# A change to a kernel

A Trainium2 kernel in raw Bass. Each change is traced through the code before it is run; then its result is given, and at the end why.

## The inputs

From the reference program:

~~~python
D_MODEL = 2048
BATCH = 1
SEQ = 256
DEPTH = 1
HEAD_DIM = 128
MOBA_HEADS = 8
MOBA_WIDTH = MOBA_HEADS * HEAD_DIM
MOBA_BLOCK = 256
MOBA_TOPK = 3
MOBA_Q_CHUNK = 16
DN_HEADS = 8
DN_WIDTH = DN_HEADS * HEAD_DIM
DN_CONV = 4
DN_CHUNK = 64
NORM_EPS = 1e-6
IN_SPLITS = (MOBA_WIDTH, MOBA_WIDTH, MOBA_WIDTH, MOBA_WIDTH,
             3 * DN_WIDTH, DN_WIDTH,
             DN_HEADS, DN_HEADS,
             D_MODEL, D_MODEL)
IN_WIDTH = sum(IN_SPLITS)
kernel_name = "moba_gated_deltanet_hybrid"
_drawn_inputs = setup_inputs
def setup_inputs(seed: int = 0) -> dict:
    key = jax.random.key(seed)
    ks = jax.random.split(key, 12)
    f32 = jnp.float32
    nrm = lambda k, shape, scale: jax.random.normal(k, shape, f32) * scale
    x = jax.random.normal(ks[0], (BATCH, SEQ, D_MODEL), f32)
    norm_gain = 1.0 + nrm(ks[1], (DEPTH, D_MODEL), 0.02)
    w_in = nrm(ks[2], (DEPTH, D_MODEL, IN_WIDTH), D_MODEL ** -0.5)
    conv_w = nrm(ks[3], (DEPTH, DN_CONV, 3 * DN_WIDTH), DN_CONV ** -0.5)
    a_log = jnp.log(jax.random.uniform(ks[4], (DEPTH, DN_HEADS), f32, 1.0, 16.0))
    dt = jnp.exp(jax.random.uniform(ks[5], (DEPTH, DN_HEADS), f32, math.log(1e-3), math.log(1e-1)))
    dt_bias = dt + jnp.log(-jnp.expm1(-dt))
    dn_norm_gain = 1.0 + nrm(ks[6], (DEPTH, HEAD_DIM), 0.02)
    w_branch_a = nrm(ks[7], (DEPTH, MOBA_WIDTH, D_MODEL), MOBA_WIDTH ** -0.5)
    w_branch_b = nrm(ks[8], (DEPTH, DN_WIDTH, D_MODEL), DN_WIDTH ** -0.5)
    w_out = nrm(ks[9], (DEPTH, D_MODEL, D_MODEL), D_MODEL ** -0.5)
    final_norm_gain = 1.0 + nrm(ks[10], (D_MODEL,), 0.02)
    return {"x": x, "norm_gain": norm_gain, "w_in": w_in, "conv_w": conv_w,
            "a_log": a_log, "dt_bias": dt_bias, "dn_norm_gain": dn_norm_gain,
            "w_branch_a": w_branch_a, "w_branch_b": w_branch_b, "w_out": w_out,
            "final_norm_gain": final_norm_gain}
def setup_inputs(seed=0):
    import zlib
    import numpy as np
    out = dict(_drawn_inputs(seed))
    spreads = {}
    factors = {'norm_gain': 4.98, 'dn_norm_gain': 8.0, 'final_norm_gain': 2.866}
    for name, (base, spread) in spreads.items():
        noise = np.random.default_rng([zlib.crc32(name.encode()), seed]).standard_normal(out[name].shape)
        drawn = base * np.exp(spread * noise) if base else spread * noise
        out[name] = __import__('jax').numpy.asarray(drawn.astype(out[name].dtype))
    for name, factor in factors.items():
        out[name] = (out[name] * factor).astype(out[name].dtype)
    return out
~~~

## The kernel

This version passes the check below. Parts that the changes do not touch are left out, as marked.

~~~python
from contextlib import ExitStack
import concourse.bass as bass
from concourse import mybir
ALU = mybir.AluOpType
ACT = mybir.ActivationFunctionType
# ... lines 6 to 11 stand in the diff
KT = D // P
H = 8
W = H * P
CH = 512
# ... lines 16 to 20 left out
NC = D // CH
RING = 4
UK = 2
UNITS = 3 * KT // UK
SLOTS = 3 * KT
LEAD = 3
BU = H // UK
OU = KT // UK
FIRST_A = H * UNITS
FIRST_B = FIRST_A + NC * BU
FIRST_O = FIRST_B + NC * BU
LEVELS = 2
BS = 32
EPS = 1e-6
SCALE = float(P) ** -0.5
FAR = -1e30
C_CONV, C_CUM, C_BETA, C_REST, C_SLOPE, C_ALL = 0, 12, 14, 16, 17, 18
# ... lines 38 to 51 stand in the diff
    with ctx:
        def sb(name, shape, dt=F32):
            return ctx.enter_context(nc.sbuf_tensor(name, shape, dt))
        def sem(name):
            return ctx.enter_context(nc.semaphore(name))
# ... lines 57 to 59 left out
        xt_hi = sb("xt_hi", [P, KT, SEQ], F32R)
        xt_lo = sb("xt_lo", [P, KT, SEQ], F32R)
        ya_hi = sb("ya_hi", [P, H, SEQ], F32R)
        ya_lo = sb("ya_lo", [P, H, SEQ], F32R)
        yb_hi = sb("yb_hi", [P, H, SEQ], F32R)
        yb_lo = sb("yb_lo", [P, H, SEQ], F32R)
        wba_parts = yb_hi[:, 0:2, :].rearrange("p a n -> p (a n)").rearrange("p (k e n) -> p k e n", k=KT, e=2)
# ... lines 67 to 73 left out
        ident = sb("ident", [P, P])
# ... lines 75 to 94 left out
        sp = sb("sp", [P, 4, T, H])
# ... lines 96 to 100 left out
        conv = sb("conv", [P, 3, SEQ])
        convs = sb("convs", [P, 3 * SEQ])
        baT = convs[0:4 * H, 2 * SEQ:3 * SEQ]
# ... lines 104 to 134 left out
        yb = sb("yb", [P, T, P])
        mo_nat = sb("mo_nat", [P, T, CH])
        mo_z = sb("mo_z", [P, T, P])
        moT = sb("moT", [P, 2, SEQ])
        sm = sb("sm", [P, 3 * P])
        prob = sb("prob", [P, 3 * P])
# ... lines 141 to 146 stand in the diff
        dn_ps = ctx.enter_context(nc.psum_tensor("dn_ps", [P, 2 * CH], F32))
        mo_ps = ctx.enter_context(nc.psum_tensor("mo_ps", [P, 2 * CH], F32))
        A, B = dn_ps[:, 0:CH], dn_ps[:, CH:2 * CH]
        C, E = mo_ps[:, 0:CH], mo_ps[:, CH:2 * CH]
# ... lines 151 to 182 left out
        xs_set, sub_step, xc_ready = sem("xs_set"), sem("sub_step"), sem("xc_ready")
        xe_ready, xo_ready, xf_ready = sem("xe_ready"), sem("xo_ready"), sem("xf_ready")
        y_done, y_ready, xy_done = sem("y_done"), sem("y_ready"), sem("xy_done")
        y0_done, y0_ready, cross_done, r1_ready, y1_done, y1_ready, o_done = (sem(n) for n in (
# ... lines 187 to 200 stand in the diff
        gain_landed, sum_ready, f_squared = sem("gain_landed"), sem("sum_ready"), sem("f_squared")
        f_total, f_mean, fr_ready, f_gained = (sem(n) for n in (
            "f_total", "f_mean", "fr_ready", "f_gained"))
        last_gained, y_act, y_dve, stored, stored_act = (sem(n) for n in (
# ... lines 205 to 212 left out
        def x_bank(k):
            bank = pj[1][:, 0, :] if k == 1 else [A, B, C, E][k // 2 % 4]
            return bank[:, 0:SEQ] if k < 2 else bank[:, k % 2 * SEQ:(k % 2 + 1) * SEQ]
        def parts(number):
            spare = number - (FIRST_O + NC * OU - RING)
            if spare < 0:
                return w_hi[:, number % RING, :], w_lo[:, number % RING, :]
            cs = slice(spare % 2 * UK * CH, (spare % 2 + 1) * UK * CH)
            return tuple(m[:, :, :].rearrange("p h t -> p (h t)")[:, cs]
# ... lines 222 to 227 stand in the diff
                gate_col = OFF_GATE if first else sp.snap(h * CH + OFF_GATE)
                for j in range(UNITS):
                    slot = j % RING
                    if first and j < XU:
                        cs = slice(j * UK * P, (j + 1) * UK * P)
                        sp.dma_start(x_sb[:, :, cs], x[:, cs].rearrange("(t p) n -> p t n", p=P)
                                     ).then_inc(x_landed[j], 16)
                    used = None if first and j < RING else h * UNITS + j - RING + 1
# ... lines 236 to 241 stand in the diff
                        if j < UNITS // 3 * 2:
                            branch = 1 if j < UNITS // 3 else 0
                            dst = dst.rearrange("p (a n) -> p a n", a=4)
                            src = w_in[r, branch * 4 * W:(branch + 1) * 4 * W].rearrange(
                                "p (a w) -> p a w", a=4)[:, :, bass.ds(head_col, P)]
                        else:
# ... lines 248 to 253 stand in the diff
                        sp.dma_start(wba[:, :].rearrange("p (k n) -> p k n", k=KT),
                                     w_in[:, OFF_BETA:OFF_GATE].rearrange("(k p) n -> p k n", p=P)
                                     ).then_inc(wba_landed, 16)
                    if first and j == 6:
                        sp.dma_start(alog[:, :], a_log.rearrange("(a n) -> a n", a=1).to_broadcast([P, H])
                                     ).then_inc(small_landed, 16)
                        sp.dma_start(dtb[:, :], dt_bias.rearrange("(a n) -> a n", a=1).to_broadcast([P, H])
                                     ).then_inc(small_landed, 16)
                    if first and j == UNITS // 3 * 2:
                        sp.wait_ge(cum_turned, 1)
                        sp.dma_start(cum_rows.rearrange("t (h p) -> (t h) p", p=P), cumT[:, :]).then_inc(cum_stored, 16)
                    if not first and j == 2:
                        sp.wait_ge(cum_stored, 16)
                        sp.dma_start(cum_row[:, :, :], cum_rows[:, bass.ds(head_col, P)].rearrange("(a t) n -> a t n", a=1).to_broadcast([P, T, P])
                                     ).then_inc(cum_landed, 16)
                    if first and j == 8:
                        sp.dma_start(dn_gain[:, :], dn_norm_gain.rearrange("(a n) -> a n", a=1).to_broadcast([P, P])
                                     ).then_inc(gain_row_landed, 16)
            iteration(0, True)
            with sp.Fori(1, H) as h:
                iteration(h, False)
            def chunk(wmat, c, units, first_unit):
                col = c * CH if isinstance(c, int) else sp.snap(c * CH)
                for j in range(units):
                    slot = j % RING
                    sp.wait_ge(lo_ready, c * units + (first_unit + j - RING + 1))
                    for i in reversed(range(UK)):
# ... lines 281 to 288 stand in the diff
                chunk(w_out, c, OU, FIRST_O)
                if c == 0:
                    sp.wait_ge(merged, T * NC)
                    for j in range(NC):
                        sp.dma_start(gate[:, j, :, :], x[:, j * CH:(j + 1) * CH].rearrange("(t p) n -> p t n", p=P)
                                     ).then_inc(x_again[j], 16)
                    sp.wait_ge(mT_done, 2 * NC)
                    sp.dma_start(gate[:, NC:NC + NC // 2, :, :].rearrange("p c t n -> p (c t n)"),
# ... lines 297 to 299 left out
            for t, count, cs in ((0, 1, (0, n)), (0, 2, (n, D)), (1, 3, (CH, 2 * CH)), (1, 4, (2 * CH, n)), (1, 5, (n, D))):
                sp.wait_ge(y_dve, count)
                src = last[:, t:t + 1, :] if cs[0] == n else gate[:, cs[0] // CH:cs[1] // CH, t, :]
                sp.dma_start(out[t * P:(t + 1) * P, cs[0]:cs[1]].rearrange("p (c n) -> p c n", n=CH),
                             src).then_inc(stored, 16)
            sp.wait_ge(stored, 16 * 5)
            sp.wait_ge(stored_act, 16)
        @block.gpsimd
        def _(pool):
            pool.memset(ident[:, :], 0.0).then_inc(const_step, 1)
            pool.wait_ge(const_step, 1)
            pool.affine_select(out=ident[:, :], in_=ident[:, :], compare_op=ALU.not_equal, fill=1.0, base=0,
# ... lines 312 to 355 left out
            pool.tensor_tensor(blocks_half[:, :], ident[:, :], half[:, 2:3].to_broadcast([P, P]), ALU.mult).then_inc(const_step, 1)
            pool.tensor_tensor(diag[:, 0:64], ident[:, 0:64], ident[:, 64:128], ALU.add).then_inc(const_step, 1)
# ... lines 358 to 386 left out
            def head(h, first):
# ... lines 388 to 394 left out
                row = tabs[:, bass.ds(h, 1), :]
# ... lines 396 to 427 left out
            with pool.Fori(1, H) as h:
# ... lines 429 to 441 left out
        def _(pe):
            def keep_busy(n):
                for _ in range(n):
                    pe.transpose(pj[1][:, 1, 0:P], ident[:, :], ident[:, :])
# ... lines 446 to 448 left out
            pe.transpose(E[:, 0:KT], gains[:, :], ident[0:KT, 0:KT]).then_inc(cols_turned, 1)
            def turn_x(g):
# ... lines 451 to 455 left out
                for q in range(4):
                    k, t = 2 * g + q // 2, q % 2
                    mm = pe.transpose(x_bank(k)[:, t * P:(t + 1) * P], x_sb[:, t, k * P:(k + 1) * P], ident[:, :])
                mm.then_inc(x_turned, 1)
            def unit(slot, number, hi, lo, k0, bank, kt_all, free, between=None):
                pe.wait_ge(lo_ready, number + 1)
                for t in range(T):
                    if k0 == 0:
                        free(t)
                    for i in range(UK):
# ... lines 466 to 470 left out
                        mm = pe.matmul(bank[:, t, :], lo[:, k, tok], w_hi[:, slot, cs], start=False,
                                       stop=(k == kt_all - 1))
                    if t == T - 1:
                        mm.then_inc(unit_used, 1)
                    elif k == kt_all - 1:
                        mm.then_inc(tile0_done, 1)
                    if between is not None:
                        between(t)
            def first_unit():
# ... lines 480 to 482 left out
                for k in range(UK):
# ... lines 484 to 488 left out
                    for t in range(T):
# ... lines 490 to 493 left out
                        mm = pe.matmul(pj[0][:, t, :], xt_lo[:, k, tok], w_hi[:, 0, cs], start=False, stop=False)
                mm.then_inc(unit_used, 1)
                turn_x(2)
            def dn_step(s, h, first=False):
                if s == S_TURN:
                    pe.wait_ge(dn_nat_ready, T * h + T)
                    if not first:
                        pe.wait_ge(yb_ready, T * h)
                    for p in range(3):
                        for t in range(T):
                            mm = pe.transpose(dn_ps[:, (p * T + t) * P:(p * T + t + 1) * P],
                                              dn_nat[:, t, p * P:(p + 1) * P], ident[:, :])
                    mm.then_inc(dn_turned, 1)
                if first and s == S_DEC_FIRST:
                    pe.wait_ge(hs_ready, h + 1)
                    pe.wait_ge(cum_cols_ready, T)
                    pe.transpose(E[0:T * H, 2 * P:3 * P], cum_cols[:, :, :].rearrange("p t h -> p (t h)"), ident[:, :])
                    for t in range(T):
                        mm = pe.transpose(E[:, t * P:(t + 1) * P], hs[:, C_CUM + t:C_CUM + t + 1].to_broadcast([P, P]),
                                          ident[:, :])
                    mm.then_inc(dec_done, 1)
                if s == S_KK:
# ... lines 516 to 523 stand in the diff
                        pe.wait_ge(dsub_ready, 5)
                        pe.wait_ge(cum_turned, 1)
                    else:
                        pe.wait_ge(ya_ready, T * h)
                    for t in range(T):
                        mm = pe.transpose(E[:, t * P:(t + 1) * P], convs[:, t * P:(t + 1) * P], ident[:, :])
                    mm.then_inc(nat_done, 1)
                if s == S_XT:
                    pe.wait_ge(v_ready, (LEVELS + 1) * h + LEVELS)
                    pe.transpose(B[:, 0:P], v[:, :], ident[:, :]).then_inc(vT_done, 1)
# ... lines 534 to 543 left out
                if s == S_Y0:
                    pe.wait_ge(xf_ready, T * h + 1)
                    pe.matmul(A[:, 0:P], xf[:, 0, :], vb[:, 0, :], start=True, stop=True).then_inc(y0_done, 1)
                if s == S_R1:
# ... lines 548 to 550 left out
                if s == S_Y1:
                    pe.wait_ge(r1_ready, h + 1)
                    pe.wait_ge(xf_ready, T * h + T)
                    pe.matmul(A[:, P:2 * P], xf[:, 1, :], r1[:, :], start=True, stop=True).then_inc(y1_done, 1)
                if s == S_O:
# ... lines 556 to 567 stand in the diff
                    pe.wait_ge(vb_ready, T * h + T)
                    for p in range(2):
                        for t in range(T):
                            mm = pe.transpose(C[:, (p * T + t) * P:(p * T + t + 1) * P],
                                              mo_nat[:, t, p * P:(p + 1) * P], ident[:, :])
                    mm.then_inc(mo_turned, 1)
                if s == M_QK:
                    pe.wait_ge(moT_ready, h + 1)
                    pe.wait_ge(q_squared, T * h + T)
                    pe.matmul(E[:, 0:P], moT[:, 0, 0:P], moT[:, 1, 0:P], start=True, stop=True)
                    pe.matmul(E[:, P:3 * P], moT[:, 0, P:2 * P], moT[:, 1, :], start=True, stop=True).then_inc(qk_done, 1)
                if s == M_PT:
                    pe.wait_ge(prob_ready, T * h + T)
                    for i in range(3):
                        mm = pe.transpose(C[:, i * P:(i + 1) * P], prob[:, i * P:(i + 1) * P], ident[:, :])
                    mm.then_inc(pt_done, 1)
                if s == M_PV:
                    pe.wait_ge(pt_ready, h + 1)
                    v = [mo_nat[:, t, 2 * P:3 * P] for t in range(T)]
# ... lines 587 to 597 stand in the diff
                n = 2 * H
                for k in range(KT):
                    pe.matmul(E[0:2 * n, 0:SEQ], wba_parts[:, k, :, :].rearrange("p e n -> p (e n)"), xt_hi[:, k, :],
                              start=(k == 0), stop=False)
                    mm = pe.matmul(E[0:n, 0:SEQ], wba_parts[:, k, 0, :], xt_lo[:, k, :], start=False, stop=(k == KT - 1))
                mm.then_inc(ba_done, 1)
            def beta_decay_turned():
                pe.wait_ge(baT_ready, 1)
                n = 2 * H
                for t in range(T):
                    mm = pe.matmul(C[:, t * n:(t + 1) * n], baT[:, t * P:(t + 1) * P], fold[:, :], start=True, stop=True)
                mm.then_inc(ba_turned, 1)
            def cumulate():
# ... lines 611 to 614 left out
                pe.matmul(C[:, 64:64 + T * H], causal[:, :], g, start=True, stop=True)
                pe.matmul(C[:, 128:128 + T * H], ones[:, :], g, start=True, stop=True)
                pe.matmul(C[:, 192:192 + H], causal_flip[:, :], gl[:, 1, :], start=True, stop=True)
                pe.matmul(C[:, 256:256 + H], flip[:, :], beta[:, 1, :], start=True, stop=True).then_inc(cum_done, 1)
            def iteration(h, first):
                for j in range(1 if first else 0, UNITS):
# ... lines 621 to 634 left out
                    def between(t, j=j):
# ... lines 636 to 638 left out
                        if first and s == 5:
                            pe.wait_ge(taps_landed, 16)
                            pe.transpose(pj[1][:, 0, SEQ:SEQ + 96], rows[:, :], ident[0:96, 0:96]).then_inc(taps_turned, 1)
                        if not first:
                            dn_step(s + SLOTS, h - 1)
                        dn_step(s, h, first)
                        mo_step(s, h, first)
# ... lines 646 to 654 left out
            with pe.Fori(1, H) as h:
                iteration(h, False)
            def branch(c, hi, lo, first_unit, number, dn):
                for j in range(BU):
# ... lines 659 to 665 left out
                    def between(t, j=j):
                        dn_step(dn + T * j + t + SLOTS, H - 1)
                    if c == 0 and j == BU - 1:
                        pe.wait_ge(ya_lo_ready, H)
                    unit(j % RING, first_unit + c * BU + j, hi, lo, UK * j, pj[number % 2], H, free, between)
            for c in range(NC):
                branch(c, ya_hi, ya_lo, FIRST_A, c, 2 * BU * c)
            def turn_merged(c):
# ... lines 674 to 677 left out
                for half in range(2):
                    for q in range(4):
                        i, t = 2 * half + q // 2, q % 2
                        mm = pe.transpose(ps[:, (4 * half + q) * P:(4 * half + q + 1) * P],
                                          gate[:, NC + c, t, i * P:(i + 1) * P], ident[:, :])
                    mm.then_inc(mT_done, 1)
            for c in range(NC):
# ... lines 685 to 689 left out
                for j in range(BU):
                    if c == 0 and j == BU - 1:
                        pe.wait_ge(yb_lo_ready, H)
                    unit(j % RING, FIRST_B + c * BU + j, yb_hi, yb_lo, UK * j, pj[c % 2], H, free)
# ... lines 694 to 709 left out
            for t, units in ((0, range(RING)), (1, range(RING)), (0, range(RING, OU)), (1, range(RING, OU))):
                if units[0] == 0:
                    pe.wait_ge(sum_ready, T * (c - 2) + t + 1)
                tok = slice(t * P, (t + 1) * P)
                for unit_k in units:
# ... lines 715 to 718 left out
                    for i in range(UK):
# ... lines 720 to 723 left out
                        mm = pe.matmul(pj[c % 2][:, t, :], xt_lo[:, k, tok], hi[:, cs], start=False, stop=(k == KT - 1))
                    if t == T - 1:
                        mm.then_inc(unit_used, 1)
                    elif unit_k == OU - 1:
                        mm.then_inc(tile0_done, 1)
        @block.scalar
        def _(act):
            def split(slot, number, landed, first=False):
                act.wait_ge(w_landed[slot], landed - 16 if slot == 0 else landed)
                if not first:
                    act.wait_ge(unit_used, number - RING + 1)
                act.activation(w_hi[:, slot, :], w_raw[:, slot, :], ACT.Copy).then_inc(hi_ready, 1)
            act.wait_ge(ident_made, 1)
            act.activation(fr[:, 0, 0:1], ident[:, 0:1], ACT.Copy).then_inc(table_loaded, 1)
            act.wait_ge(cols_ready, 1)
            for g in range(XU):
                act.wait_ge(x_turned, g + 1)
                for k in (2 * g, 2 * g + 1):
                    act.activation(xt_hi[:, k, :], x_bank(k), ACT.Copy,
                                   scale=cols[:, 96 + k:97 + k]).then_inc(xt_hi_ready, 1)
                    if k == 0:
                        act.wait_ge(first_landed, 16)
                        act.activation(w_hi[:, 0, 0:CH], w_raw[:, 0, 0:CH], ACT.Copy).then_inc(first_hi, 1)
                    if k == 1:
                        act.wait_ge(w_landed[0], 16)
                        act.activation(w_hi[:, 0, CH:], w_raw[:, 0, CH:], ACT.Copy).then_inc(hi_ready, 1)
                if g > 0:
                    split(g % RING, g, (g // RING + 1) * 32, g < RING)
            def start_stats():
                act.wait_ge(wba_landed, 16)
                act.activation(wba_parts[:, :, 0, :], wba[:, :].rearrange("p (k n) -> p k n", k=KT),
                               ACT.Copy).then_inc(wba_hi_ready, 1)
                act.activation(gate[:, NC:NC + NC // 2, :, :].rearrange("p c t n -> p (c t n)"), x_sb[:, 0, :], ACT.Square,
                               accum_out=rx[:, 0:1]).then_inc(x_squared_act, 1)
            def tables():
                act.wait_ge(ba_done, 1)
                act.activation(baT[:, :], E[0:4 * H, 0:SEQ], ACT.Copy).then_inc(baT_ready, 1)
                act.wait_ge(rx_ready, 1)
                act.wait_ge(ba_turned, 1)
                for t in range(T):
                    act.activation(ba[:, t, :], C[:, t * 2 * H:(t + 1) * 2 * H], ACT.Copy,
# ... lines 765 to 767 left out
                act.wait_ge(tab_step, 2)
                act.activation(sp[:, 1, :, :], sp[:, 1, :, :], ACT.Exp).then_inc(tab_act, 1)
                act.wait_ge(small_landed, 32)
# ... lines 771 to 776 stand in the diff
                        act.wait_ge(rx_ready, 1)
                    if not first:
                        act.wait_ge(dn_turned, h)
                        act.wait_ge(dn_z_ready, h)
                        act.wait_ge(o_squared, T * h)
                    for t in range(T):
                        wait_chunk(act, t, 3 * h, UNITS * h + UNITS // 3 - 1)
                        act.activation(dn_nat[:, t, :], pj[0][:, t, :], ACT.Copy,
# ... lines 785 to 788 left out
                if s == S_SILU:
# ... lines 790 to 793 left out
                    act.activation(convs[:, 2 * P:].rearrange("p (a n) -> p a n", n=P)[:, 0:4:3, :],
                                   conv[:, 1:3, SEQ - 1:P - 1:-1], ACT.Silu).then_inc(convs_ready, 1)
                    act.activation(convs[:, 3 * P:5 * P].rearrange("p (a n) -> p a n", n=P),
                                   conv[:, 1:3, 0:P], ACT.Silu).then_inc(convs_ready, 1)
                    if not first:
                        act.wait_ge(yb_ready, T * h)
# ... lines 800 to 807 left out
                if s == S_KK + 2:
# ... lines 809 to 811 left out
                    for t in range(T):
                        act.activation(vb[:, t, :], C[:, t * P:(t + 1) * P], ACT.Copy,
                                       scale=kn[:, 3, t:t + 1]).then_inc(vb_ready, 1)
                if s in S_Y:
                    act.wait_ge(y_done, LEVELS * h + S_Y.index(s) + 1)
                    act.activation(ysb[:, :], A[:, 0:P], ACT.Copy).then_inc(y_ready, 1)
                if s == S_Y0:
# ... lines 819 to 821 left out
                    act.activation(y[:, 0, :], A[:, 0:P], ACT.Copy).then_inc(y0_ready, 1)
                if s == S_Y1:
                    act.wait_ge(y1_done, h + 1)
                    act.activation(y[:, 1, :], A[:, P:2 * P], ACT.Copy).then_inc(y1_ready, 1)
                if s == S_O:
                    act.wait_ge(o_done, h + 1)
                    if not first:
                        act.wait_ge(o_mean, h)
# ... lines 830 to 838 stand in the diff
                    if not first:
                        act.wait_ge(pv_done, h)
                        act.wait_ge(mo_z_ready, h)
                    for t in range(T):
                        wait_chunk(act, t, 3 * h + 1, UNITS * h + 2 * UNITS // 3 - 1)
                        act.activation(mo_nat[:, t, :], pj[1][:, t, :], ACT.Copy,
                                       scale=rx[:, 4 + t:5 + t]).then_inc(mo_nat_ready, 1)
                if s == M_TURN:
                    act.wait_ge(mo_turned, h + 1)
                    act.activation(moT[:, :, :].rearrange("p a t -> p (a t)"), C, ACT.Copy).then_inc(moT_ready, 1)
                    if not first:
                        act.wait_ge(ya_ready, T * h)
                    act.activation(mo_z[:, :, :], mo_nat[:, :, 3 * P:4 * P], ACT.Silu).then_inc(mo_z_ready, 1)
                if s == M_EXP:
                    act.wait_ge(mx_ready, h + 1)
                    if not first:
                        act.wait_ge(rsum_ready, h)
                    act.activation(prob[:, 0:P], sm[:, 0:P], ACT.Exp, bias=mx[:, 0:1], scale=SCALE,
                                   accum_out=mx[:, 2:3]).then_inc(prob_ready, 1)
                    act.activation(prob[:, P:3 * P], sm[:, P:3 * P], ACT.Exp, bias=mx[:, 1:2], scale=SCALE,
                                   accum_out=mx[:, 3:4]).then_inc(prob_ready, 1)
# ... lines 860 to 868 stand in the diff
                act.activation(gate[:, bass.ds(h, 1), t, :].rearrange("p a n -> p (a n)"), pj[0][:, t, :],
                               ACT.Copy, scale=rx[:, 4 + t:5 + t]).then_inc(gate_ready, 1)
            def iteration(h, first):
                for s in range(SLOTS):
                    if first and s == 2 * XU - 6:
                        start_stats()
                    if first and s == 2 * XU - 1:
# ... lines 876 to 881 stand in the diff
                        gates(h, 0)
                    if s == SLOTS - 1:
                        gates(h, 1)
                    n = s // 2 + LEAD
                    if s % 2 == (1 if s >= SLOTS - 2 else 0) and not (first and n < XU):
                        split(n % RING, h * UNITS + n, (h * (UNITS // RING) + n // RING + 1) * 32)
            iteration(0, True)
            with act.Fori(1, H) as h:
                iteration(h, False)
            def tail_split(n):
                if n < FIRST_O + NC * OU - RING:
                    split(n % RING, n, (n // RING + 1) * 32)
                else:
                    slot = n % RING
                    act.wait_ge(w_landed[slot], (n // RING + 1) * 32 - (16 if slot == 0 else 0))
                    act.activation(parts(n)[0], w_raw[:, slot, :], ACT.Copy).then_inc(hi_ready, 1)
# ... lines 898 to 903 stand in the diff
                    if 0 <= n < NG:
                        if n == 0:
                            act.wait_ge(gate_ready, T * H)
                        act.activation(gate[:, n, :, :], gate[:, n, :, :], ACT.Sigmoid).then_inc(sig_ready, 1)
            def merged_hi(c):
                ps = [dn_ps, mo_ps][c % 2]
                for half in range(2):
                    act.wait_ge(mT_done, 2 * c + half + 1)
                    act.activation(xt_hi[:, 4 * c + 2 * half:4 * c + 2 * half + 2, :].rearrange("p k t -> p (k t)"),
                                   ps[:, half * CH:(half + 1) * CH], ACT.Copy).then_inc(mT_hi_ready, 1)
            for n in range(NC * BU):
                tail_split(FIRST_B + n + LEAD)
                if n % BU == 2 and n > BU:
                    merged_hi(n // BU - 1)
# ... lines 918 to 936 left out
            act.activation(sq[:, 1, 0:SEQ], gate[:, c, 1, 0:SEQ], ACT.Square,
# ... lines 938 to 940 left out
            act.activation(gate[:, 0, 1, :], gate[:, 0, 1, :], ACT.Copy, scale=fr[:, 2, 1:2]).then_inc(y_act, 1)
# ... lines 942 to 944 left out
        def _(dve):
# ... lines 946 to 952 left out
            for g in range(XU):
# ... lines 954 to 965 left out
                if g == 4:
                    dve.wait_ge(taps_turned, 1)
                    dve.tensor_copy(cols[:, 0:96], pj[1][:, 0, SEQ:SEQ + 96]).then_inc(cols_ready, 1)
            def start_stats():
# ... lines 970 to 977 left out
                dve.tensor_tensor(fold[:, :], ident[0:2 * n, 0:n], ident[0:2 * n, n:2 * n], ALU.add).then_inc(wba_lo_ready, 1)
# ... lines 979 to 984 left out
            def tables():
                dve.wait_ge(ba_ready, T)
                dve.wait_ge(small_landed, 32)
                dve.tensor_tensor(sp[:, 0, :, :], ba[:, :, H:2 * H], dtb[:, None, :].to_broadcast([P, T, H]),
                                  ALU.add).then_inc(tab_step, 1)
                dve.wait_ge(tab_step, 1)
                dve.scalar_tensor_tensor(out=sp[:, 1, :, :], in0=sp[:, 0, :, :], scalar=-1.0, in1=sp[:, 0, :, :],
# ... lines 992 to 997 left out
                dve.scalar_tensor_tensor(out=sp[:, 3, :, :], in0=sp[:, 0, :, :], scalar=0.0, in1=sp[:, 2, :, :],
                                         op0=ALU.max, op1=ALU.add).then_inc(tab_step, 1)
                dve.wait_ge(tab_step, 3)
                dve.scalar_tensor_tensor(out=gl[:, :, :], in0=sp[:, 3, :, :], scalar=-1.0,
                                         in1=alog[:, None, :].to_broadcast([P, T, H]), op0=ALU.mult,
                                         op1=ALU.mult).then_inc(g_ready, 1)
            def tables_cumulated():
                dve.wait_ge(const_made, 1)
                dve.wait_ge(cum_done, 1)
                c0 = C[:, 64:64 + T * H].rearrange("p (t h) -> p t h", t=T)
                dve.tensor_copy(cum[:, 0, :, :], c0).then_inc(cum_ready, 1)
                dve.wait_ge(cum_ready, 1)
                dve.tensor_tensor(cum[:, 1, :, :], C[:, 128:128 + T * H].rearrange("p (t h) -> p t h", t=T),
# ... lines 1011 to 1014 left out
                dve.tensor_copy(tabs[:, :, C_CUM + 1], C[:, 192:192 + H]).then_inc(tabs_ready, 1)
                dve.tensor_copy(tabs[:, :, C_BETA], beta[:, 0, :]).then_inc(tabs_ready, 1)
                dve.tensor_copy(tabs[:, :, C_BETA + 1], C[:, 256:256 + H]).then_inc(tabs_ready, 1)
                dve.tensor_copy(tabs[:, :, C_REST], cum[:, 1, 0, :]).then_inc(tabs_ready, 1)
                dve.tensor_copy(cum_cols[:, 0, :], cum[:, 0, 0, :]).then_inc(cum_cols_ready, 1)
                dve.tensor_copy(cum_cols[:, 1, :], C[:, 192:192 + H]).then_inc(cum_cols_ready, 1)
# ... lines 1021 to 1029 left out
            def dn_step(s, h, first=False):
# ... lines 1031 to 1051 left out
                if s in (S_TURN, S_CONV):
# ... lines 1053 to 1057 left out
                    for back in ((0, 1) if s == S_TURN else (2, 3)):
                        for p in range(3):
                            tap = hs[:, C_CONV + 4 * p + 3 - back:C_CONV + 4 * p + 4 - back]
                            u_ = dn_ps[:, p * SEQ:(p + 1) * SEQ]
                            if back == 0:
                                dve.tensor_scalar(conv[:, p, :], u_, tap, None, ALU.mult).then_inc(conv_step, 1)
                            else:
                                dve.wait_ge(conv_step, 12 * h + 3 * (back - 1) + p + 1)
                                dve.scalar_tensor_tensor(out=conv[:, p, back:SEQ], in0=u_[:, 0:SEQ - back], scalar=tap,
                                                         in1=conv[:, p, back:SEQ], op0=ALU.mult,
                                                         op1=ALU.add).then_inc(conv_step, 1)
                if s == S_KK:
# ... lines 1070 to 1074 left out
                    for t, gram in ((0, A[:, K00 * P:(K00 + 1) * P]), (1, B[:, P:2 * P])):
                        dve.tensor_tensor_reduce(xf[:, 1, :] if t else xe[:, :], gram, ident[:, :], 1.0, 0.0, ALU.mult, ALU.add,
# ... lines 1077 to 1089 left out
                    for half, at in ((0, P), (1, 0)):
                        dve.scalar_tensor_tensor(
                            out=kk[:, 2 * half:2 * half + 2, :].rearrange("p b n -> p (b n)"),
                            in0=A[:, half * SEQ:(half + 1) * SEQ], scalar=kn[:, 2, 0:1], in1=rows[:, at:at + SEQ],
# ... lines 1094 to 1143 left out
                if s == S_R1:
# ... lines 1145 to 1148 left out
                if s == S_O + 1:
                    dve.wait_ge(o_squared, T * (h + 1))
                    dve.wait_ge(qn_ready, h + 1)
                    if not first:
                        dve.wait_ge(ro_ready, h)
                    dve.scalar_tensor_tensor(out=ro[:, 0, :], in0=so[:, :], scalar=1.0 / P, in1=qn[:, :],
# ... lines 1155 to 1160 stand in the diff
                                                 in1=dn_z[:, t, :], op0=ALU.mult, op1=ALU.mult).then_inc(yb_ready, 1)
# ... lines 1162 to 1168 stand in the diff
                    dve.wait_ge(qk_done, h + 1)
                    dve.wait_ge(hs_ready, h + 1)
                    if not first:
                        dve.wait_ge(prob_ready, T * h)
                    dve.scalar_tensor_tensor(out=sm[:, :], in0=far[:, :], scalar=hs[:, C_SLOPE:C_SLOPE + 1],
                                             in1=E[:, 0:3 * P], op0=ALU.mult, op1=ALU.add).then_inc(sm_ready, 1)
                    dve.wait_ge(sm_ready, h + 1)
                    dve.tensor_reduce(mx[:, 4:5], sm[:, 0:P], AX_X, ALU.max).then_inc(max_step, 1)
                    dve.tensor_reduce(mx[:, 5:6], sm[:, P:3 * P], AX_X, ALU.max).then_inc(max_step, 1)
                    dve.wait_ge(max_step, 2 * h + 2)
                    dve.tensor_scalar(mx[:, 0:2], mx[:, 4:6], -SCALE, None, ALU.mult).then_inc(mx_ready, 1)
                if s == M_EXP + 1:
                    dve.wait_ge(prob_ready, T * h + T)
                    dve.reciprocal(mx[:, 6:8], mx[:, 2:4]).then_inc(rsum_ready, 1)
                if s == M_PV:
                    dve.wait_ge(pv_done, h + 1)
# ... lines 1185 to 1198 stand in the diff
                    if first and s == 2 * XU - 6:
                        start_stats()
                    if first and s == 2 * XU - 1:
                        tables()
                    if first and s == 2 * XU:
# ... lines 1204 to 1209 stand in the diff
                    if s % 2 == 0 and not (first and n < XU):
                        split(n % RING, h * UNITS + n)
            iteration(0, True)
            with dve.Fori(1, H) as h:
# ... lines 1214 to 1221 left out
            def gate_a(c):
                for t in range(T):
                    wait_chunk(dve, t, 3 * H + c, FIRST_A + BU * c + BU - 1)
                    dve.wait_ge(sig_ready, c + 1)
                    dve.tensor_tensor(gate[:, c, t, :], gate[:, c, t, :], pj[c % 2][:, t, :], ALU.mult).then_inc(a_gated, 1)
            def gate_b(c):
                for t in range(T):
                    wait_chunk(dve, t, 3 * H + NC + c, FIRST_B + BU * c + BU - 1)
                    g = gate[:, NC + c, t, :]
                    dve.tensor_tensor(g, g, pj[c % 2][:, t, :], ALU.mult).then_inc(b_gated, 1)
                    dve.wait_ge(b_gated, T * c + t + 1)
                    dve.tensor_tensor(g, g, gate[:, c, t, :], ALU.add).then_inc(merged, 1)
# ... lines 1234 to 1239 stand in the diff
                        gate_a(c - 1)
            def merged_lo(c):
                ps = [dn_ps, mo_ps][c % 2]
                for half in range(2):
                    dve.wait_ge(mT_hi_ready, 2 * c + half + 1)
# ... lines 1245 to 1248 left out
            for n in range(NC * BU):
# ... lines 1250 to 1252 left out
                if n % BU == 0 and n > 0:
                    gate_b(n // BU - 1)
                if n % BU == 2 and n > BU:
                    merged_lo(n // BU - 1)
# ... lines 1257 to 1292 left out
            for cs in (slice(0, SEQ), slice(SEQ, CH)):
# ... lines 1294 to 1296 left out
            dve.tensor_tensor_reduce(dn_nat[:, 0, 0:SEQ], g, g, 1.0 / D, 0.0, ALU.mult, ALU.add,
# ... lines 1298 to 1311 left out
def kernel(**inputs):
# ... lines 1313 to 1324 left out
    o = nc.dram_tensor("out_dram", (SEQ, D), F32, kind="ExternalOutput").ap()
    build(nc, *args, o)
    r = _run(nc, [arrays], core_ids=[0])
    return r.results[0]["out_dram"].reshape(1, SEQ, D)
~~~

## The check

Each version is built for the chip and then run in the instruction-level simulator with its race detector on. The run must end, and the outputs must be finite and agree with the reference within bounds. A version can fail by a data race, a semaphore race, a deadlock, NaN or inf, wrong values, a read of memory that it has not written, or a refusal by the build. The simulator fills memory that was never written with NaN and refuses most reads of bytes that still belong to an earlier tile. The race detector takes semaphore waits and drains, with what follows from them, as order. Queue order serves between TensorE's matmuls and transposes, except in the row-tile case below; on another engine it does not order a compute instruction's write after an earlier compute instruction's read, whatever the distance. It also counts as data races, when nothing orders them, two engines on one PSUM bank and 32-partition quadrant, reads included; two matmuls from different row tiles of one tiling mode into one bank and quadrant; and two Pool instructions in which different Q7 cores both read or both write the same 16 partitions, the cores being counted from each operand's start partition. A wait on an engine's compute instruction covers its earlier compute instructions. Most reads of SBUF or PSUM bytes last written under another tensor's name are refused, padding included.

## Change 1, to the kernel above

~~~diff
--- before.py
+++ after.py
@@ -6,6 +6,7 @@
 AX_X = mybir.AxisListType.X
 F32 = mybir.dt.float32
 F32R = mybir.dt.float32r
+U16 = mybir.dt.uint16
 P = 128
 SEQ, D = 256, 2048
 T = SEQ // P
@@ -38,14 +39,15 @@
 XU = KT // UK
 S_DEC, S_TURN, S_CONV, S_SILU, S_KK = 16, 18, 20, 22, 24
 S_DEC_FIRST = 20
+J_YA, J_YB = 6, 15
 SUB = {29: (0, 2), 30: (2, 4), 31: (4, 7), 32: (7, 9), 33: (9, 12), 34: (12, 14), 35: (14, 17), 36: (17, 19), 37: (19, 22),
        38: (22, 23), 39: (23, 26), 40: (26, 28), 41: (28, 31)}
 S_V = 41
 S_Y, S_XY, S_XT = [44, 50], [46, 52], 48
-S_Y0, S_R1, S_Y1, S_O, S_YT = 55, 57, 59, 61, 66
+S_Y0, S_R1, S_Y1, S_O, S_YB, S_YT = 55, 57, 59, 61, 64, 68
 Q00, Q01, K01, K00, Q11, K11 = range(6)
 D01R, D00, D01, D11, D11R = range(5)
-M_NAT, M_TURN, M_QK, M_EXP, M_PT, M_PV, M_YT = 32, 36, 38, 40, 42, 44, 46
+M_NAT, M_TURN, M_QK, M_EXP, M_PT, M_PV, M_YA, M_YT = 32, 36, 38, 40, 42, 44, 46, 51
 def build(nc, x, norm_gain, w_in, conv_w, a_log, dt_bias, dn_norm_gain, w_a, w_b, w_out,
           final_gain, out):
     ctx = ExitStack()
@@ -141,6 +143,9 @@
         probT = sb("probT", [P, 3 * P])
         mx = sb("mx", [P, 8])
         ya = sb("ya", [P, T, P])
+        halves = sb("halves", [P, 2, T * P], U16)
+        halvesT = sb("halvesT", [P, 2 * T, P], U16)
+        yT = sb("yT", [P, T * P])
         fs = sb("fs", [P, T, NC + 1])
         fr = sb("fr", [P, 3, T])
         pj = [ctx.enter_context(nc.psum_tensor(f"pj{i}", [P, T, CH], F32)) for i in range(2)]
@@ -187,14 +192,16 @@
             "y0_done", "y0_ready", "cross_done", "r1_ready", "y1_done", "y1_ready", "o_done"))
         o_squared, o_mean, ro_ready, yb_ready = (sem(n) for n in (
             "o_squared", "o_mean", "ro_ready", "yb_ready"))
-        ybT_done, yb_hi_ready, yb_lo_ready = sem("ybT_done"), sem("yb_hi_ready"), sem("yb_lo_ready")
+        yb_hi_ready, yb_lo_ready = sem("yb_hi_ready"), sem("yb_lo_ready")
+        ya_halves, yb_halves, ya_landed, yb_landed = (sem(n) for n in ("ya_halves", "yb_halves", "ya_landed", "yb_landed"))
+        yaT_ready, ybT_ready = sem("yaT_ready"), sem("ybT_ready")
         mo_z_ready, mo_turned, moT_ready, qk_done = (sem(n) for n in (
             "mo_z_ready", "mo_turned", "moT_ready", "qk_done"))
         sm_ready, mx_ready, prob_ready, rsum_ready = (sem(n) for n in (
             "sm_ready", "mx_ready", "prob_ready", "rsum_ready"))
         max_step = sem("max_step")
         pt_done, pt_ready, pv_done, ya_ready = sem("pt_done"), sem("pt_ready"), sem("pv_done"), sem("ya_ready")
-        yaT_done, ya_hi_ready, ya_lo_ready = sem("yaT_done"), sem("ya_hi_ready"), sem("ya_lo_ready")
+        ya_hi_ready, ya_lo_ready = sem("ya_hi_ready"), sem("ya_lo_ready")
         sig_ready, a_gated, b_gated, merged = sem("sig_ready"), sem("a_gated"), sem("b_gated"), sem("merged")
         mT_done, mT_hi_ready, mT_lo_ready = sem("mT_done"), sem("mT_hi_ready"), sem("mT_lo_ready")
         x_again = [sem(f"x_again{i}") for i in range(NC)]
@@ -222,6 +229,8 @@
                          for m in ((ya_hi, ya_lo), (yb_hi, yb_lo))[spare // 2])
         @block.sync
         def _(sp):
+            def turn_by_dma(landed):
+                sp.dma_start_transpose(halvesT[:, :, :], halves[:, :, :].rearrange("p e n -> p (e n)")).then_inc(landed, 16)
             sp.dma_start(gains[:, :], norm_gain.rearrange("(k c) -> k c", c=P)).then_inc(rows_landed, 16)
             def iteration(h, first):
                 head_col = h * P if first else sp.snap(h * P)
@@ -236,6 +245,10 @@
                     k = (j % (KT // UK)) * UK
                     if used is not None:
                         sp.wait_ge(lo_ready, used)
+                    if not first and j == J_YA:
+                        sp.wait_ge(ya_halves, h)
+                    if not first and j == J_YB:
+                        sp.wait_ge(yb_halves, h)
                     for i in range(UK) if first and j == 0 else reversed(range(UK)):
                         r = slice((k + i) * P, (k + i + 1) * P)
                         dst = w_raw[:, slot, i * CH:(i + 1) * CH]
@@ -248,6 +261,10 @@
                             src = w_in[r, bass.ds(gate_col, CH)]
                         landed = first_landed if first and j == 0 and i == 0 else w_landed[slot]
                         sp.dma_start(dst, src).then_inc(landed, 16)
+                    if not first and j == J_YA:
+                        turn_by_dma(ya_landed)
+                    if not first and j == J_YB:
+                        turn_by_dma(yb_landed)
                     if first and j == 1:
                         sp.dma_start(rows[:, :], conv_w.rearrange("j (b c) -> (j b) c", c=P)).then_inc(taps_landed, 16)
                     if first and j == 5:
@@ -281,8 +298,14 @@
                         k = UK * j + i
                         sp.dma_start(w_raw[:, slot, i * CH:(i + 1) * CH],
                                      wmat[k * P:(k + 1) * P, bass.ds(col, CH)]).then_inc(w_landed[slot], 16)
-            with sp.Fori(0, NC) as c:
+            for c in range(NC):
                 chunk(w_a, c, BU, FIRST_A)
+                if c == 1:
+                    sp.wait_ge(ya_halves, H)
+                    turn_by_dma(ya_landed)
+                if c == 3:
+                    sp.wait_ge(yb_halves, H)
+                    turn_by_dma(yb_landed)
             with sp.Fori(0, NC) as c:
                 chunk(w_b, c, BU, FIRST_B)
             for c in range(NC):
@@ -516,8 +539,6 @@
                     pe.wait_ge(convs_ready, 3 * (h + 1))
                     pe.matmul(A, convs[:, 3 * P:4 * P], convs[:, 0:4 * P], start=True, stop=True)
                     pe.matmul(B[:, 0:2 * P], convs[:, 2 * P:3 * P], convs[:, P:3 * P], start=True, stop=True).then_inc(kk_done, 1)
-                    if not first:
-                        pe.wait_ge(yb_lo_ready, h)
                     for t in range(T):
                         pe.transpose(C[:, t * P:(t + 1) * P], convs[:, (4 + t) * P:(5 + t) * P], ident[:, :])
                     if first:
@@ -556,12 +577,6 @@
                     pe.wait_ge(y1_ready, h + 1)
                     pe.matmul(B[:, 2 * P:3 * P], kk[:, Q01, :], y[:, 0, :], start=True, stop=False)
                     pe.matmul(B[:, 2 * P:3 * P], kk[:, Q11, :], y[:, 1, :], start=False, stop=True).then_inc(o_done, 1)
-                if s == S_YT:
-                    pe.wait_ge(yb_ready, T * h + T)
-                    pe.wait_ge(ya_lo_ready, h + 1)
-                    for t in range(T):
-                        mm = pe.transpose(C[:, t * P:(t + 1) * P], yb[:, t, :], ident[:, :])
-                    mm.then_inc(ybT_done, 1)
             def mo_step(s, h, first=False):
                 if s == M_TURN:
                     pe.wait_ge(mo_nat_ready, T * h + T)
@@ -587,11 +602,6 @@
                     pe.matmul(E[:, 0:P], probT[:, 0:P], v[0], start=True, stop=True)
                     pe.matmul(E[:, P:2 * P], probT[:, P:2 * P], v[0], start=True, stop=False)
                     pe.matmul(E[:, P:2 * P], probT[:, 2 * P:3 * P], v[1], start=False, stop=True).then_inc(pv_done, 1)
-                if s == M_YT:
-                    pe.wait_ge(ya_ready, T * h + T)
-                    for t in range(T):
-                        mm = pe.transpose(C[:, t * P:(t + 1) * P], ya[:, t, :], ident[:, :])
-                    mm.then_inc(yaT_done, 1)
             def beta_decay_inputs():
                 pe.wait_ge(wba_hi_ready, 1)
                 pe.wait_ge(wba_lo_ready, 2)
@@ -771,6 +781,11 @@
                 act.activation(alog[:, :], alog[:, :], ACT.Exp).then_inc(tab_act, 1)
                 act.wait_ge(tab_act, 2)
                 act.activation(sp[:, 2, :, :], sp[:, 1, :, :], ACT.Ln, bias=ones[:, 0:1]).then_inc(tab_act, 1)
+            def halves_of(m):
+                return m.bitcast(U16).rearrange("p (n e) -> p e n", e=2)
+            def turned_back(ready):
+                act.activation(halves_of(yT[:, :]), halvesT[:, :, :].rearrange("p (e t) n -> p e (t n)", e=2), ACT.Copy
+                               ).then_inc(ready, 1)
             def dn_step(s, h, first=False):
                 if s == S_TURN - 2:
                     if first:
@@ -830,9 +845,16 @@
                     for t in range(T):
                         act.activation(dn_nat[:, t, P:2 * P], B[:, (1 + t) * P:(2 + t) * P], ACT.Square,
                                        accum_out=so[:, t:t + 1]).then_inc(o_squared, 1)
+                if s == S_YB:
+                    act.wait_ge(yb_ready, T * h + T)
+                    act.wait_ge(ya_landed, 16 * h + 16)
+                    act.activation(halves[:, :, :], halves_of(yb[:, :, :].rearrange("p t n -> p (t n)")), ACT.Copy).then_inc(yb_halves, 1)
                 if s == S_YT:
-                    act.wait_ge(ybT_done, h + 1)
-                    act.activation(yb_hi[:, bass.ds(h, 1), :].rearrange("p a n -> p (a n)"), C[:, 0:SEQ],
+                    act.wait_ge(yb_landed, 16 * h + 16)
+                    act.wait_ge(ya_lo_ready, h + 1)
+                    turned_back(ybT_ready)
+                    act.wait_ge(ybT_ready, h + 1)
+                    act.activation(yb_hi[:, bass.ds(h, 1), :].rearrange("p a n -> p (a n)"), yT[:, :],
                                    ACT.Copy).then_inc(yb_hi_ready, 1)
             def mo_step(s, h, first=False):
                 if s == M_NAT:
@@ -860,9 +882,18 @@
                 if s == M_PT:
                     act.wait_ge(pt_done, h + 1)
                     act.activation(probT[:, :], C[:, 0:3 * P], ACT.Copy).then_inc(pt_ready, 1)
+                if s == M_YA:
+                    act.wait_ge(ya_ready, T * h + T)
+                    if not first:
+                        act.wait_ge(yb_landed, 16 * h)
+                    act.activation(halves[:, :, :], halves_of(ya[:, :, :].rearrange("p t n -> p (t n)")), ACT.Copy).then_inc(ya_halves, 1)
                 if s == M_YT:
-                    act.wait_ge(yaT_done, h + 1)
-                    act.activation(ya_hi[:, bass.ds(h, 1), :].rearrange("p a n -> p (a n)"), C[:, 0:SEQ],
+                    act.wait_ge(ya_landed, 16 * h + 16)
+                    if not first:
+                        act.wait_ge(yb_lo_ready, h)
+                    turned_back(yaT_ready)
+                    act.wait_ge(yaT_ready, h + 1)
+                    act.activation(ya_hi[:, bass.ds(h, 1), :].rearrange("p a n -> p (a n)"), yT[:, :],
                                    ACT.Copy).then_inc(ya_hi_ready, 1)
             def gates(h, t):
                 wait_chunk(act, t, 3 * h + 2, UNITS * h + UNITS - 1)
@@ -876,6 +907,7 @@
                         tables()
                     if not first:
                         dn_step(s + SLOTS, h - 1)
+                        mo_step(s + SLOTS, h - 1)
                     dn_step(s, h, first)
                     mo_step(s, h, first)
                     if s == SLOTS - 2:
@@ -898,6 +930,7 @@
             for c in range(NC):
                 for j in range(BU):
                     dn_step(2 * BU * c + 2 * j + SLOTS, H - 1)
+                    mo_step(2 * BU * c + 2 * j + SLOTS, H - 1)
                     tail_split(FIRST_A + BU * c + j + LEAD)
                     dn_step(2 * BU * c + 2 * j + 1 + SLOTS, H - 1)
                     n = BU * c + j - 5
@@ -1155,6 +1188,8 @@
                                              op0=ALU.mult, op1=ALU.add).then_inc(o_mean, 1)
                     dve.wait_ge(dn_zg_ready, h + 1)
                     dve.wait_ge(ro_ready, h + 1)
+                    if not first:
+                        dve.wait_ge(yb_halves, h)
                     r = ro[:, 1, :]
                     for t in range(T):
                         dve.scalar_tensor_tensor(out=yb[:, t, :], in0=B[:, (1 + t) * P:(2 + t) * P], scalar=r[:, t:t + 1],
@@ -1162,7 +1197,7 @@
                 if s == S_YT + 1:
                     dve.wait_ge(yb_hi_ready, h + 1)
                     hd = bass.ds(h, 1)
-                    dve.tensor_tensor(yb_lo[:, hd, :], C[:, 0:SEQ].rearrange("p (a n) -> p a n", a=1),
+                    dve.tensor_tensor(yb_lo[:, hd, :], yT[:, :].rearrange("p (a n) -> p a n", a=1),
                                       yb_hi[:, hd, :].bitcast(F32), ALU.subtract).then_inc(yb_lo_ready, 1)
             def mo_step(s, h, first=False):
                 if s == M_QK:
@@ -1185,14 +1220,14 @@
                     dve.wait_ge(rsum_ready, h + 1)
                     dve.wait_ge(mo_z_ready, h + 1)
                     if not first:
-                        dve.wait_ge(yaT_done, h)
+                        dve.wait_ge(ya_halves, h)
                     for t in range(T):
                         dve.scalar_tensor_tensor(out=ya[:, t, :], in0=E[:, t * P:(t + 1) * P], scalar=mx[:, 6 + t:7 + t],
                                                  in1=mo_z[:, t, :], op0=ALU.mult, op1=ALU.mult).then_inc(ya_ready, 1)
                 if s == M_YT:
                     dve.wait_ge(ya_hi_ready, h + 1)
                     hd = bass.ds(h, 1)
-                    dve.tensor_tensor(ya_lo[:, hd, :], C[:, 0:SEQ].rearrange("p (a n) -> p a n", a=1),
+                    dve.tensor_tensor(ya_lo[:, hd, :], yT[:, :].rearrange("p (a n) -> p a n", a=1),
                                       ya_hi[:, hd, :].bitcast(F32), ALU.subtract).then_inc(ya_lo_ready, 1)
             def iteration(h, first):
                 for s in range(SLOTS):
@@ -1204,6 +1239,7 @@
                         tables_cumulated()
                     if not first:
                         dn_step(s + SLOTS, h - 1)
+                        mo_step(s + SLOTS, h - 1)
                     dn_step(s, h, first)
                     mo_step(s, h, first)
                     n = s // 2 + LEAD
@@ -1234,6 +1270,7 @@
             for c in range(NC):
                 for j in range(BU):
                     dn_step(2 * BU * c + 2 * j + SLOTS, H - 1)
+                    mo_step(2 * BU * c + 2 * j + SLOTS, H - 1)
                     tail_split(FIRST_A + BU * c + j + LEAD)
                     dn_step(2 * BU * c + 2 * j + 1 + SLOTS, H - 1)
                     if c > 0 and j == 1:
~~~

### Trace

1. The hunks in order.
 - Constants: `U16` added; `J_YA, J_YB = 6, 15`; `S_YB = 64`; `S_YT` 66 to 68; `M_YA = 46`; `M_YT` 46 to 51.
 - SBUF: `halves`, `halvesT` (U16) and `yT` (F32), 1024 bytes per partition each.
 - Semaphores: `yaT_done`, `ybT_done` out; `ya_halves`, `yb_halves`, `ya_landed`, `yb_landed`, `yaT_ready`, `ybT_ready` in.
 - Sync: `turn_by_dma`; waits and transposes at j = 6 and 15; the w_a loop becomes a Python loop, with transposes after c = 1 and c = 3.
 - PE: both y transposes into C go, with their waits, and the `yb_lo_ready` wait at S_KK.
 - Scalar: `halves_of`, `turned_back`, steps S_YB and M_YA, new S_YT and M_YT bodies, and `mo_step` calls at `+ SLOTS`, with `h - 1` in the loop and `H - 1` in the tail.
 - Vector: waits on `yb_halves`/`ya_halves`, reads of `yT` in place of C, and the same extra `mo_step` calls.

2. Layout. `halves[p, e, t*128+q]` holds half e of `y[p, t, q]`. A 128 x 512 transpose into four 128-wide blocks gives `halvesT[q, (e t), p]`. `turned_back` reads it as `p e (t n)` and writes `yT[q, t*128+p]`, which is what C held. The copies carry integers up to 65535. The ScalarE computes in fp32, so they are exact. The transpose is 2-byte, goes to SBUF, and is issued from SP, as the Trainium skill's DMA page requires. That page also asks for 32-byte alignment. The base addresses depend on allocations left out, so that point stays unsettled. The space total cannot be formed; growth is 3 KiB.

3. Is `halves` overwritten under a DMA? M_YA waits `yb_landed, 16 * h`, that is, the yb transposes of heads 0 to h-1. S_YB waits `ya_landed, 16 * h + 16`. Each copy therefore follows the preceding transpose's full count. The sync side waits `ya_halves, h` or `yb_halves, h` before it issues. Both directions close.

4. Is `halvesT` overwritten while the Scalar engine reads it? The yb transpose of head g waits `yb_halves` g+1. That increment comes from S_YB, after M_YT of head g in the Scalar stream, and a wait covers earlier instructions. The ya transpose of head g+1 waits on M_YA at slot 46 of iteration g+1, after `turned_back(ybT_ready)` at slot 20. This closes within the loop. All transposes come from SP, so there is one transposing stream.

5. `yT`: S_YT waits `ya_lo_ready, h + 1`, and M_YT waits `yb_lo_ready, h`. The Vector subtract behind each waited for the hi copy, so both readers are finished. The Scalar read after its own write has `yaT_ready`/`ybT_ready` between. The `ya` and `yb` rewrites wait for `ya_halves, h` and `yb_halves, h`. These close.

6. Removed PE waits. With the y transposes gone, C before S_KK was last used at M_PT. Its Scalar reader increments `pt_ready`, and PE waits `pt_ready, h + 1` at M_PV. E still has `ya_ready, T * h` at S_KK, or the dsub/cum waits in the first iteration. No uncovered C reader remains among the printed lines.

7. Does the loop progress? Take iteration h = 1.
 - At j = 6 sync waits `lo_ready` 24+6-4+1 = 27. The Vector split at slot 46 of iteration 0 has n = 26, which makes 27. M_YA of head 0 ran on the Scalar engine at slot 46, before its split 26 at slot 47. The transpose is issued, and M_YT (51-48 = slot 3) can pass.
 - At j = 15 sync waits `lo_ready` 36, from split 35 at slot 16. S_YB runs at slot 16 (64-48), before that split. S_YT at slot 20 then gets `yb_landed` 16.
 - Iteration 4 has the same offsets: `lo_ready` 99 and 108, `ya_halves` 4. Iteration 7 turns head 6. Inside an iteration s takes every value 0 to 47, so `mo_step(s + SLOTS, h - 1)` meets 51 at s = 3. `ya_lo_ready` is 7 after iteration 7.

8. Who runs step 51 for head 7? Only the tail can. On both engines it calls `dn_step(2 * BU * c + 2 * j + SLOTS, H - 1)`, then the new `mo_step(2 * BU * c + 2 * j + SLOTS, H - 1)`, then `tail_split`, then `dn_step(2 * BU * c + 2 * j + 1 + SLOTS, H - 1)`. BU = 8/2 = 4 and SLOTS = 48.
 - c = 0 gives `mo_step` arguments 48, 50, 52, 54.
 - c = 1 gives 56, 58, 60, 62.
 - c = 3 ends with 72, 74, 76, 78.
 All are even. The odd call exists for `dn_step` only, and `M_YT` is 51. Could a neighbouring line supply it? The rest of the Scalar loop body is the sigmoid block, and the rest of the Vector body is `gate_a(c - 1)`; neither calls `mo_step`. Step 51 for head 7 is thus skipped on both engines.

9. Who waits for it? PE in `branch`: `if c == 0 and j == BU - 1: pe.wait_ge(ya_lo_ready, H)`, with H = 8. The only increment of `ya_lo_ready` is in the Vector M_YT step, which has run for heads 0 to 6. PE stops before unit FIRST_A+3, so `unit_used` stays at FIRST_A+3.

10. Could later, unprinted code free it? The Scalar engine at c = 1, j = 0 calls `tail_split(FIRST_A + 7)`, whose split waits `unit_used` FIRST_A+7-4+1 = FIRST_A+4. It never comes. The Vector split of that unit, also in the tail loop, needs the hi half or the same unit, so Vector code past the loop is behind this stall too. PE, Scalar and Vector all stop, and sync then starves on `lo_ready`. Even without PE, S_YT of head 7 (68, slot 20: c = 2, j = 2) waits `ya_lo_ready` 8 on the Scalar engine.

11. Remaining places. S_YB = 64 and S_YT = 68 fall on even tail steps, and S_YT+1 = 69 on the odd `dn_step` call, so the yb side is reached by parity. The sync tail passes Python integers through `isinstance(c, int)`, as the w_out loop does. Its transpose after c = 1 is not the cause, since nothing would consume it for ya's lo half anyway.

12. Weighing. The handoffs of `halves`, `halvesT` and `yT` are ordered. Alignment and space are unsettled and have no printed evidence against them. The skipped step 51 is certain on every schedule: `ya_lo_ready` stays at 7 against a PE wait for 8. The forecast is a hang in the tail, at the first w_a chunk.

Verdict before the run: it deadlocks (chance of passing: 3 in 100).

### Result

The version deadlocked.

~~~text
DeadlockException: Deadlock detected!
simulate(): machine quiescent with 7 timeline(s) still parked — deadlock:
  The program has branches, so an instruction said to be still to come may never run.
  Core 0: PE is stuck at I-1859 (EventSemaphore, just before kernel.py:492): ya_lo_ready (Sem231) is 7 and must be >= 8. Everything found on this core that adds to it has run; DVE I-3805 (TensorTensor, kernel.py:1230) is the last in program order.
  Core 0: PL is stuck at I-848 (TensorTensor, kernel.py:406): o_mean (Sem206) is 7 and must be >= 8. DVE I-4338 (TensorScalarPtr, kernel.py:1187) would add 1, but comes 10 instructions after I-4321, where DVE is stuck.
  Core 0: ACT is stuck at I-3216 (EventSemaphore, just before kernel.py:837): y0_done (Sem198) is 7 and must be >= 8. PE I-1873 (Matmult, kernel.py:567) would add 1, but comes 13 instructions after I-1859, where PE is stuck.
  Core 0: SP is stuck at I-499 (DMACopy, kernel.py:299): lo_ready (Sem105) is 199 and must be >= 200. DVE I-4321 (TensorTensor, kernel.py:981) would add 1, but DVE is stuck at it; 56 more instructions would add to it.
  Core 0: DVE is stuck at I-4321 (TensorTensor, kernel.py:981): hi_ready (Sem104) is 199 and must be >= 200. ACT I-3220 (Activation, kernel.py:745) would add 1, but comes 3 instructions after I-3216, where ACT is stuck; 56 more instructions would add to it.
~~~

## Trying a fix

Step 8 already finds this: the tail's `mo_step` calls are all even and `M_YT` is 51. The message has PE holding `ya_lo_ready` 7 against 8; ACT's `y0_done` and DVE's `hi_ready` waits stand behind it. A repair must give head 7 a reachable, even step.

~~~diff
--- before.py
+++ after.py
@@ -48,5 +48,5 @@
 Q00, Q01, K01, K00, Q11, K11 = range(6)
 D01R, D00, D01, D11, D11R = range(5)
-M_NAT, M_TURN, M_QK, M_EXP, M_PT, M_PV, M_YA, M_YT = 32, 36, 38, 40, 42, 44, 46, 51
+M_NAT, M_TURN, M_QK, M_EXP, M_PT, M_PV, M_YA, M_YT = 32, 36, 38, 40, 42, 44, 46, 52
 def build(nc, x, norm_gain, w_in, conv_w, a_log, dt_bias, dn_norm_gain, w_a, w_b, w_out,
           final_gain, out):
~~~

Step 52 is slot 4 in the loop and c = 0, j = 2 in the tail, before PE's wait at j = 3. Sync needs only `lo_ready` 196 to issue head 7's ya transpose, given by the split at j = 0. The yb transpose needs 204, given at c = 2, j = 0, before step 68. The handoffs of `halvesT` and `yT` keep their order. Space does not change. Races or values in the tail, hidden by the hang, remain the risk. Chance of passing: 82 in 100.

The patched version passed the check.

The run confirms the reachable step and its order in the simulator; the patched version was not run on a chip. The patch cures the fault and keeps the whole change, with `M_YT` one step later. Two words are too strong: "must give head 7 a reachable, even step", since odd `mo_step` calls would serve too, and "Sync needs only `lo_ready` 196", since `sp.wait_ge(ya_halves, H)` also stands before that transpose.

## Why change 1 failed

The rule comes from the code: a wait needs increments that add up to its count, so a step numbered SLOTS or higher has to be among the numbers that the tail passes when a wait counts its increment for the last head and nothing else supplies it. Before the change `M_YT` was 46, inside the loop's 48 steps, so head 7 ran it in its own iteration. A chip would hang too, because no instruction supplies the missing increment.

The trace in hindsight. The forecast of a hang was right. Steps 8 and 9 decided it and hold.

Step 10 gives Scalar's wait in `tail_split(FIRST_A + 7)`. The run stopped Scalar earlier, at `y0_done`, on step 55 of c = 0, j = 3. The Vector stop in step 10 and the starving of sync match the message.

Step 2 left alignment and space open. The version was built, so the space sufficed, and the patched version passed with those lines unchanged, so the check raised nothing over alignment. The base addresses themselves are not printed. The ordering found in steps 3 to 6 agrees with the pass of the patched version. No second fault showed.

To carry over. When a software-pipelined step is moved past the loop length, list the exact step numbers that each engine's tail passes to that function, parity included. Then compare the semaphore's total with the final wait.
